# A change to a kernel

A Trainium2 kernel in Tile for eight cores. Each change is traced through the code before it is run; then its result is given, and at the end why.

## The inputs

From the reference program:

~~~python
D_MODEL = 1024
BATCH = 1
SEQ = 2048
DEPTH = 1
N_META = 16
ATT_HEAD_DIM = 128
ATT_HEADS = D_MODEL // ATT_HEAD_DIM
ATT_WIDTH = ATT_HEADS * ATT_HEAD_DIM
LRU_WIDTH = D_MODEL
LRU_BLOCK_DIM = 64
LRU_BLOCKS = LRU_WIDTH // LRU_BLOCK_DIM
MIX_WIDTH = ATT_WIDTH + LRU_WIDTH
IN_WIDTH = 4 * ATT_WIDTH + 2 * LRU_WIDTH
CONV_WIDTH = 4
LRU_C = 8.0
Q_BLOCK = 128
RMS_EPS = 1e-6
kernel_name = "hymba_stickbreak_rglru_hybrid"
_drawn_inputs = setup_float32
def setup_float32(seed: int = 0) -> dict:
    key = jax.random.key(0)
    ks = jax.random.split(key, 16)
    f32 = jnp.float32
    x = jax.random.normal(ks[0], (BATCH, SEQ, D_MODEL), f32)
    meta_tokens = jax.random.normal(ks[1], (N_META, D_MODEL), f32)
    pre_g = 1.0 + 0.02 * jax.random.normal(ks[2], (DEPTH, D_MODEL), f32)
    post_g = 1.0 + 0.02 * jax.random.normal(ks[3], (DEPTH, D_MODEL), f32)
    w_in = jax.random.normal(ks[4], (DEPTH, D_MODEL, IN_WIDTH), f32) * D_MODEL ** -0.5
    w_out = jax.random.normal(ks[5], (DEPTH, MIX_WIDTH, D_MODEL), f32) * MIX_WIDTH ** -0.5
    att_out_g = 1.0 + 0.02 * jax.random.normal(ks[6], (DEPTH, ATT_WIDTH), f32)
    lru_out_g = 1.0 + 0.02 * jax.random.normal(ks[7], (DEPTH, LRU_WIDTH), f32)
    conv_w = jax.random.normal(ks[8], (DEPTH, CONV_WIDTH, LRU_WIDTH), f32) * CONV_WIDTH ** -0.5
    conv_b = 0.1 * jax.random.normal(ks[9], (DEPTH, LRU_WIDTH), f32)
    gate_a_w = jax.random.normal(ks[10], (DEPTH, LRU_BLOCKS, LRU_BLOCK_DIM, LRU_BLOCK_DIM), f32) * LRU_BLOCK_DIM ** -0.5
    gate_a_b = 0.1 * jax.random.normal(ks[11], (DEPTH, LRU_WIDTH), f32)
    gate_x_w = jax.random.normal(ks[12], (DEPTH, LRU_BLOCKS, LRU_BLOCK_DIM, LRU_BLOCK_DIM), f32) * LRU_BLOCK_DIM ** -0.5
    gate_x_b = 0.1 * jax.random.normal(ks[13], (DEPTH, LRU_WIDTH), f32)
    a_c = jax.random.uniform(ks[14], (DEPTH, LRU_WIDTH), f32, 0.9, 0.999)
    a0 = a_c ** (1.0 / LRU_C)
    lru_lambda = jnp.log(a0) - jnp.log1p(-a0)
    return {"x": x, "meta_tokens": meta_tokens, "pre_g": pre_g, "post_g": post_g,
            "w_in": w_in, "w_out": w_out, "att_out_g": att_out_g, "lru_out_g": lru_out_g,
            "conv_w": conv_w, "conv_b": conv_b, "gate_a_w": gate_a_w, "gate_a_b": gate_a_b,
            "gate_x_w": gate_x_w, "gate_x_b": gate_x_b, "lru_lambda": lru_lambda}
def setup_float32(seed=0):
    import zlib
    import numpy as np
    out = dict(_drawn_inputs(seed))
    spreads = {}
    factors = {'pre_g': 2.768,
     'post_g': 4.242,
     'att_out_g': 5.473,
     'lru_out_g': 5.939,
     'gate_a_b': 5.026,
     'gate_x_b': 3.06}
    for name, (base, spread) in spreads.items():
        noise = np.random.default_rng([zlib.crc32(name.encode()), seed]).standard_normal(out[name].shape)
        drawn = base * np.exp(spread * noise) if base else spread * noise
        out[name] = __import__('jax').numpy.asarray(drawn.astype(out[name].dtype))
    for name, factor in factors.items():
        out[name] = (out[name] * factor).astype(out[name].dtype)
    return out
def setup_inputs():
    return {k: jnp.asarray(v).astype(jnp.bfloat16) for k, v in setup_float32(0).items()}
~~~

## The kernel

This version passes the check below.

~~~python
import ml_dtypes
import numpy as np
import concourse.bass as bass
from concourse import mybir
F32 = mybir.dt.float32
BF = mybir.dt.bfloat16
A = mybir.ActivationFunctionType
O = mybir.AluOpType
AX = mybir.AxisListType
ALL = ("core_a", "core_b", "hbm")
G = [list(range(8))]
EPS = 1e-6
NWARM = 12
SCALE = float(1.0 / np.sqrt(128.0).astype(np.float32))
def input_shard_spec():
    return {
        "conv_w": (None, None, ALL),
        "conv_b": (None, ALL),
        "gate_a_b": (None, ALL),
        "gate_x_b": (None, ALL),
        "lru_lambda": (None, ALL),
        "att_out_g": (None, ALL),
        "lru_out_g": (None, ALL),
        "gate_a_w": (None, ALL, None, None),
        "gate_x_w": (None, ALL, None, None),
    }
PIECES = ((0, 4), (4, 2), (6, 1), (7, 1))
def shape_of(p):
    T = 32 * PIECES[p][1]
    return T, 128 // T, 8 * T
COL = {1: 0, 2: 512, 3: 768}
def piece_of(i):
    j = i // 2
    p = next(p for p, (a, n) in enumerate(PIECES) if j < a + n)
    return p, 4 * (i % 2), 32 * (j - PIECES[p][0])
def kernel(tc, ins, outs):
    nc = tc.nc
    out = outs[0][0]
    x = ins["x"][0]
    with (
        tc.sbuf_pool(name="const", bufs=1) as cp,
        tc.sbuf_pool(name="work", bufs=2) as wp,
        tc.psum_pool(name="ps", bufs=2) as ps,
    ):
        ident_d = nc.inline_tensor(np.eye(128).astype(ml_dtypes.bfloat16), name="ident_d")
        qi = np.arange(128)
        mask_np = np.where(qi[None, :] < qi[:, None], 0.0, -1e30).astype(ml_dtypes.bfloat16)
        mask_d = nc.inline_tensor(mask_np, name="mask_d")
        same = [qi[None, :] % t == qi[:, None] % t for t in (64, 32)]
        gm_d = nc.inline_tensor(np.concatenate(same, axis=1).astype(np.float32), name="gm_d")
        pid = nc.sync.partition_id()
        xloc = cp.tile([128, 4, 1024], BF, name="xloc", tag="rt")
        ident = cp.tile([128, 128], BF, name="ident")
        for b, n in ((0, 1), (1, 1), (2, 2)):
            nc.scalar.dma_start(
                out=xloc[:, b : b + n], in_=x[128 * b : 128 * (b + n), :].rearrange("(b p) d -> p b d", p=128)
            )
            if b == 0:
                nc.scalar.dma_start(out=ident[:], in_=ident_d[:])
        rows = cp.tile([32, 128], BF, name="rows")
        nc.vector.memset(rows[:], 0.0)
        nc.scalar.dma_start(out=rows[0:8, :], in_=ins["pre_g"][0].rearrange("(a p) -> a p", p=128))
        xres0 = cp.tile([128, 1024], BF, name="xres0")
        xres1 = cp.tile([128, 1024], BF, name="xres1")
        xown = [xres0[:]] + [xres1[:, COL[p] : COL[p] + shape_of(p)[2]] for p in (1, 2, 3)]
        def load_own(p):
            T, G_, N = shape_of(p)
            for j in range(PIECES[p][1]):
                for g in range(G_):
                    k = g * T + 32 * j
                    nc.sync.dma_start(
                        out=xown[p][k : k + 32, :],
                        in_=x[bass.ds(pid * 32 + 256 * (PIECES[p][0] + j), 32), g * N : g * N + N],
                    )
        prow = cp.tile([32, 128], BF, name="prow")
        nc.vector.memset(prow[:], 0.0)
        nc.gpsimd.dma_start(out=prow[8:12, :], in_=ins["conv_w"][0])
        for j, n in enumerate(["conv_b", "gate_a_b", "gate_x_b", "lru_lambda", "att_out_g", "lru_out_g"]):
            nc.gpsimd.dma_start(out=prow[12 + j : 13 + j, :], in_=ins[n][:, :])
        win = cp.tile([128, 8, 6, 128], BF, name="win")
        wv = ins["w_in"][0].rearrange("(a p) c -> p a c", p=128)
        def load_win(g):
            nc.sync.dma_start(out=win[:, :, g, :], in_=wv[:, :, bass.ds(pid * 128 + g * 1024, 128)])
        xg2 = wp.tile([128, 2048], BF, name="xg2", tag="yl")
        xg = xg2[:, 0:1024]
        nc.sync.dma_start(out=xg, in_=x[bass.ds(pid * 128 + 512, 128), :])
        load_win(0)
        load_win(1)
        xsh2 = wp.tile([128, 2048], BF, name="xsh2", tag="yl")
        xsh, xsh_h = xsh2[:, 0:1024], xsh2[:, 1024:1536]
        nc.sync.dma_start(out=xsh, in_=x[bass.ds((pid // 2) * 128 + 1536, 128), :])
        nc.sync.dma_start(out=xsh_h, in_=x[bass.ds((pid // 2) * 128 + 1536, 128), bass.ds((pid % 2) * 512, 512)])
        xm = wp.tile([16, 1024], BF, name="xm", tag="om", bufs=4)
        nc.sync.dma_start(out=xm[:, 0:1024], in_=ins["meta_tokens"][:, :])
        load_win(2)
        load_win(3)
        load_win(4)
        load_win(5)
        mask = cp.tile([128, 128], BF, name="mask")
        nc.sync.dma_start(out=mask[:], in_=mask_d[:])
        gw = {}
        for n in ("gate_a_w", "gate_x_w"):
            t = cp.tile([128, 128], BF, name=n)
            nc.vector.memset(t[:], 0.0)
            nc.sync.dma_start(out=t[0:64, 0:64], in_=ins[n][0, 0])
            nc.sync.dma_start(out=t[64:128, 64:128], in_=ins[n][0, 1])
            gw[n] = t
        for p in range(4):
            load_own(p)
        pg = cp.tile([128, 1024], BF, name="pg")
        nc.sync.dma_start(out=pg[:], in_=ins["post_g"][0:1, :].broadcast_to([128, 1024]))
        mhalf = cp.tile([128, 1], F32, name="mhalf")
        nc.vector.memset(mhalf[:], -0.5)
        eps8 = cp.tile([128, 1], F32, name="eps8")
        nc.vector.memset(eps8[:], EPS / 8)
        epsv = cp.tile([128, 1], F32, name="epsv")
        nc.vector.memset(epsv[:], EPS)
        ones = cp.tile([128, 1], BF, name="ones")
        nc.vector.memset(ones[:], 1.0)
        u03 = cp.tile([128, 2, 4096], BF, name="u03", tag="u03")
        u0 = u03[:, 0].rearrange("p (a b t) -> p a b t", a=8, b=4)
        ag = [
            cp.tile([128, 8, 8, 128], BF, name="ag0", tag="ag0")[:],
            u03[:, 1].rearrange("p (r a t) -> p r a t", r=8, a=4),
        ]
        uTm = cp.tile([128, 8, 128], BF, name="uTm")
        nc.gpsimd.memset(uTm[:], 0.0)
        def rstd(msum, q):
            r = wp.tile([128, 1], F32, name="rs_r", tag="rs_r", bufs=4)
            nc.gpsimd.tensor_tensor(out=r[q, :], in0=msum, in1=mhalf[q, :], op=O.pow)
            return r
        def norm_sq(src, n, on_act=True):
            sq = wp.tile([n, 1024], BF, name="sq", tag="sq")
            ss = wp.tile([n, 1], F32, name="ss", tag="ss", bufs=4)
            if on_act:
                nc.scalar.activation(sq[:], src, A.Square, accum_out=ss[:])
            else:
                nc.vector.scalar_tensor_tensor(
                    out=sq[:], in0=src, scalar=1.0, in1=src, op0=O.mult, op1=O.mult, accum_out=ss[:]
                )
            return ss
        def norm_root(ss, n):
            r = wp.tile([n, 1], F32, name="nr", tag="nr", bufs=4)
            nc.scalar.activation(r[:], ss[:], A.Sqrt, scale=1.0 / 1024.0, bias=epsv[0:n, :])
            return r
        def norm_x(src, r, n, na=8):
            nc.vector.reciprocal(out=r[:], in_=r[:])
            xs = wp.tile([n, 1024], BF, name="xs", tag="xs")
            nc.vector.tensor_scalar(out=xs[:, 0 : na * 128], in0=src, scalar1=r[:, 0:1], scalar2=None, op0=O.mult)
            pt = ps.tile([128, 8, 128], BF, name="pt", tag="wT")
            for a in range(na):
                nc.tensor.transpose(pt[:, a, 0:n], xs[:, a * 128 : (a + 1) * 128], ident[0:n, 0:n])
            return pt
        def norm_out(pt, dst, n, na=8):
            nc.vector.tensor_copy(out=dst, in_=pt[:, 0:na, 0:n])
        def gather(p, un):
            with tc.collective(replica_groups=G, shared_outs=[ag[p]], sems=1, stream=f"ag{p}") as cc:
                inc = cc.remote_dma_broadcast_einops(
                    ag[p].rearrange("p r a t -> p r (a t)"),
                    un[:].rearrange("p a t -> p (a t)"),
                    remote_sem=cc.sems[0],
                    repeat="R p f -> S p R f",
                )
                cc.wait_inc(cc.sems[0], inc, acquire=[ag[p]])
        preg = cp.tile([128, 8], BF, name="preg")
        def scale_win(g, eng):
            eng.tensor_tensor(
                out=win[:, :, g, :],
                in0=win[:, :, g, :],
                in1=preg[:].unsqueeze(2).broadcast_to([128, 8, 128]),
                op=O.mult,
            )
        prm = cp.tile([128, 32], F32, name="prm")
        conv_b, ga_b, gx_b, lam, att_g, lru_g = (prm[:, 12 + j : 13 + j] for j in range(6))
        cdiag = cp.tile([128, 4, 128], BF, name="cdiag")
        c8 = cp.tile([128, 1], F32, name="c8")
        c8n = cp.tile([128, 1], F32, name="c8n")
        sp = cp.tile([128, 1], F32, name="sp")
        def params():
            prm_ps = ps.tile([128, 32], BF, name="prm_ps", tag="mm")
            nc.tensor.transpose(prm_ps[:], prow[:], ident[0:32, 0:32])
            nc.vector.tensor_copy(out=prm[:], in_=prm_ps[:])
            nc.vector.tensor_scalar(out=sp[:], in0=lam, scalar1=-1.0, scalar2=None, op0=O.mult)
            nc.vector.tensor_tensor(out=sp[:], in0=sp[:], in1=lam, op=O.max)
            nc.scalar.activation(sp[:], sp[:], A.Sigmoid)
            nc.scalar.activation(sp[:], sp[:], A.Ln)
            nc.vector.scalar_tensor_tensor(out=sp[:], in0=lam, scalar=0.0, in1=sp[:], op0=O.min, op1=O.add)
            nc.vector.tensor_scalar(out=c8[:], in0=sp[:], scalar1=-8.0, scalar2=None, op0=O.mult)
            nc.vector.tensor_scalar(out=c8n[:], in0=sp[:], scalar1=8.0, scalar2=None, op0=O.mult)
            for j in range(4):
                nc.vector.tensor_scalar(
                    out=cdiag[:, j], in0=ident[:], scalar1=prm[:, 8 + j : 9 + j], scalar2=None, op0=O.mult
                )
        wout = cp.tile([128, 16, 1024], BF, name="wout")
        wo = ins["w_out"][0].rearrange("(a p) c -> p a c", p=128)
        def load_wout():
            for h in range(2):
                nc.vector.tensor_copy(out=wout[:, 8 * h, 0:2], in_=ag[1][:, 7, 3, 126:128])
                nc.sync.dma_start(out=wout[:, h * 8 : (h + 1) * 8], in_=wo[:, h * 8 : (h + 1) * 8])
        NP = 17 * 128
        kT = cp.tile([128, NP], BF, name="kT")
        qT = cp.tile([128, 2048], BF, name="qT")
        v = cp.tile([128, 17, 128], BF, name="v")
        ga = cp.tile([128, 2048], BF, name="ga")
        gl = cp.tile([128, 2048], BF, name="gl")
        xl = cp.tile([128, 4 + 2064], BF, name="xl")
        nc.vector.memset(xl[:, 0:3], 0.0)
        def u(g, a):
            if g == 0:
                return u0[:, a]
            if g == 3:
                return ag[1][:, a // 4 :: 2, a % 4, :]
            return ag[0][:, 4 * (g - 1) : 4 * g, a, :]
        def ub(g, b, a):
            if g == 0:
                return u0[:, a, b]
            if g == 3:
                return ag[1][:, 2 * b + a // 4, a % 4, :]
            return ag[0][:, 4 * (g - 1) + b, a, :]
        def proj(which, g, use):
            p = ps.tile([128, 512], F32, name="mm", tag="mm")
            for a in range(8):
                nc.tensor.matmul(p[:], lhsT=win[:, a, which, :], rhs=u(g, a), start=a == 0, stop=a == 7)
                if a % 2 == 1 and a < 7:
                    yield
            use(p)
            yield
        def proj_meta(which):
            p = ps.tile([128, 16], F32, name="mm", tag="mm")
            for a in range(8):
                nc.tensor.matmul(p[:], lhsT=win[:, a, which, :], rhs=uTm[:, a, 112:128], start=a == 0, stop=a == 7)
            return p
        def proj_q(g):
            cp_ = nc.scalar.copy if g < 3 else nc.vector.tensor_copy
            return proj(0, g, lambda p: cp_(qT[:, g * 512 : (g + 1) * 512], p[:]))
        def proj_k(g):
            cp_ = nc.scalar.copy if g < 3 else nc.vector.tensor_copy
            return proj(1, g, lambda p: cp_(kT[:, 128 + g * 512 : 128 + (g + 1) * 512], p[:]))
        def proj_x(g):
            return proj(4, g, lambda p: nc.scalar.copy(xl[:, 19 + g * 512 : 19 + (g + 1) * 512], p[:]))
        def proj_v(g):
            p = ps.tile([128, 4, 128], F32, name="mm", tag="mm")
            for b in range(4):
                for a in range(8):
                    nc.tensor.matmul(p[:, b], lhsT=ub(g, b, a), rhs=win[:, a, 2, :], start=a == 0, stop=a == 7)
                if b < 3:
                    yield
            nc.vector.tensor_copy(out=v[:, 1 + 4 * g : 5 + 4 * g], in_=p[:])
            yield
        def gate(which, g, dst, gvec):
            def use(p):
                s = wp.tile([128, 512], BF, name="sg", tag="sg")
                nc.scalar.activation(s[:], p[:], A.Sigmoid)
                nc.vector.scalar_tensor_tensor(
                    out=dst[:, g * 512 : (g + 1) * 512], in0=p[:], scalar=gvec, in1=s[:], op0=O.mult, op1=O.mult
                )
            return proj(which, g, use)
        def gate_a(g):
            return gate(3, g, ga, att_g)
        def gate_l(g):
            return gate(5, g, gl, lru_g)
        mA = [cp.tile([128, 8, 16 * n + 1], F32, name=f"mA{p}") for p, (_, n) in enumerate(PIECES)]
        mL = [cp.tile([128, 8, 65 + 2 * p], F32, name=f"mL{p}") for p in range(2)]
        class Unit:
            def __init__(self, i, hi, first):
                self.i, self.hi, self.first = i, hi, first
                self.c1 = hi // 128
                self.c0 = max(0, self.c1 - 8)
                self.last = self.c0 == 0
        def units_of(i):
            hi, first = 128 * (i + 2), True
            while hi > 0:
                yield Unit(i, hi, first)
                hi, first = hi - 1024, False
        carry = {}
        def stage_z(U):
            i, hi, base = U.i, U.hi, U.c0 * 128
            prev = None if U.first else carry[i]
            w = U.w = wp.tile([128, 1024], BF, name="w", tag="w", bufs=5)
            if U.last:
                nc.gpsimd.memset(w[:, 0:112], 0.0)
            P = wp.tile([128, 1026], F32, name="P", tag="P", bufs=3)
            n1 = hi - base
            if prev is None:
                nc.gpsimd.memset(P[:, n1 : n1 + 1], 1.0)
            else:
                (nc.vector if i == 15 and U.last else nc.gpsimd).tensor_copy(out=P[:, n1 : n1 + 1], in_=prev)
            for s in range(2):
                lo = max(112, base, hi - 512)
                n, l = hi - lo, lo - base
                if n <= 0:
                    break
                om = wp.tile([128, 520], F32, name="om", tag="om", bufs=4)
                z = ps.tile([128, 512], F32, name="z", tag="z")
                diag = U.first and s == 0
                nc.tensor.matmul(z[:, 0:n], lhsT=qT[:, i * 128 : (i + 1) * 128], rhs=kT[:, lo:hi], start=True, stop=not diag)
                if diag:
                    nc.tensor.matmul(z[:, n - 128 : n], lhsT=ident[:], rhs=mask[:], start=False, stop=True)
                nc.scalar.activation(om[:, 0:n], z[:, 0:n], A.Sigmoid, scale=-SCALE)
                nc.vector.tensor_tensor_scan(
                    out=P[:, l : l + n][:, ::-1],
                    data0=om[:, 0:n][:, ::-1],
                    data1=om[:, 0:n][:, ::-1],
                    initial=1.0 if prev is None else prev,
                    op0=O.mult,
                    op1=O.min,
                )
                eng = nc.vector if i == 15 and (U.last or (s == 1 and not U.first)) else nc.gpsimd
                eng.tensor_tensor(out=w[:, l : l + n], in0=P[:, l + 1 : l + n + 1], in1=P[:, l : l + n], op=O.subtract)
                prev = P[:, l : l + 1]
                hi = lo
            carry[i] = prev
        def stage_t(U):
            n = U.c1 - U.c0
            pt = ps.tile([128, 8, 128], BF, name="wT_ps", tag="wT")
            for c in range(n):
                nc.tensor.transpose(pt[:, c], U.w[:, c * 128 : (c + 1) * 128], ident[:])
            U.wt = wp.tile([128, 8, 128], BF, name="wt", tag="wt", bufs=3)
            if U.i == 15 and n == 8 and not U.first:
                nc.vector.tensor_copy(out=U.wt[:, 0:4], in_=pt[:, 0:4])
                nc.scalar.copy(U.wt[:, 4:8], pt[:, 4:8])
            elif U.i >= 12 and (U.i < 15 or U.first):
                nc.scalar.copy(U.wt[:, 0:n], pt[:, 0:n])
            else:
                nc.vector.tensor_copy(out=U.wt[:, 0:n], in_=pt[:, 0:n])
        oacc = {}
        def stage_v(U):
            i, n = U.i, U.c1 - U.c0
            if U.first:
                oacc[i] = ps.tile([128, 128], F32, name="o", tag="o")
            o = oacc[i]
            for c in range(n):
                nc.tensor.matmul(
                    o[:], lhsT=v[:, U.c0 + c], rhs=U.wt[:, c], start=U.first and c == 0, stop=U.last and c == n - 1
                )
            if U.last:
                finish(o[:], i)
        pending = []
        def finish(o_ap, i):
            p, s0, t0 = piece_of(i)
            m = mA[p]
            T2 = 16 * PIECES[p][1]
            sq = wp.tile([128, 128], BF, name="osq", tag="osq")
            nc.scalar.activation(sq[:], o_ap, A.Square, scale=1.0 / 32.0)
            nc.vector.tensor_tensor(
                out=m[:, s0 : s0 + 4, t0 // 2 : t0 // 2 + 16].bitcast(BF),
                in0=o_ap.rearrange("p (k t) -> p k t", k=4),
                in1=ga[:, i * 128 : (i + 1) * 128].rearrange("p (k t) -> p k t", k=4),
                op=O.mult,
            )
            if i % 2 == 1 and i // 2 in [j for j, _ in PIECES[:3]]:
                announce(rA[p], m)
            if i == 13:
                nc.vector.tensor_copy(out=rA[3][:, 0, 0:1], in_=m[:, s0, t0 // 2 : t0 // 2 + 1])
            def sums():
                s = ps.tile([128, 4], F32, name="ss_ps", tag="o")
                T, G_, _ = shape_of(p)
                for g in range(G_):
                    q = slice(g * T + t0, g * T + t0 + 32)
                    for j in range(4):
                        nc.tensor.matmul(
                            s[q, j : j + 1],
                            lhsT=sq[:, j * 32 : (j + 1) * 32],
                            rhs=ones[:],
                            start=True,
                            stop=True,
                            tile_position=(0, q.start),
                        )
                rows_ = [slice(0, 128)] if T == 32 else [slice(g * T + t0, g * T + t0 + 32) for g in range(G_)]
                for q in rows_:
                    if i == 15:
                        nc.scalar.activation(m[q, s0 : s0 + 4, T2], s[q, 0:4], A.Identity, bias=eps8[:])
                    else:
                        nc.vector.tensor_scalar(out=m[q, s0 : s0 + 4, T2], in0=s[q, 0:4], scalar1=EPS / 8, scalar2=None, op0=O.add)
                if i % 2 == 1 and i // 2 in [j + n - 1 for j, n in PIECES]:
                    exchange(mA[p], rA[p], f"A{p}")
            pending.append(sums)
        def meta_k():
            p = proj_meta(1)
            nc.vector.tensor_copy(out=kT[:, 112:128], in_=p[:])
        def meta_x():
            p = proj_meta(4)
            nc.vector.tensor_copy(out=xl[:, 3:19], in_=p[:])
            yield
        def meta_v():
            p = ps.tile([128, 128], F32, name="mm", tag="mm")
            for a in range(8):
                nc.tensor.matmul(p[:], lhsT=uTm[:, a, :], rhs=win[:, a, 2, :], start=a == 0, stop=a == 7)
            nc.vector.tensor_copy(out=v[:, 0], in_=p[:])
        rt = cp.tile([128, 2064], F32, name="rt", tag="rt")
        it = cp.tile([128, 2064], BF, name="it")
        xc = cp.tile([128, 2064], BF, name="xc")
        av = cp.tile([128, 2064], F32, name="av")
        def lru_pieces(g):
            return ([(0, 16)] if g == 0 else []) + [(16 + g * 512, 512)]
        def lru_conv(g):
            for lo, n in lru_pieces(g):
                p = ps.tile([128, 512], F32, name="mm", tag="mm")
                for j in range(4):
                    nc.tensor.matmul(p[:, 0:n], lhsT=cdiag[:, j], rhs=xl[:, lo + j : lo + j + n], start=j == 0, stop=j == 3)
                nc.scalar.activation(xc[:, lo : lo + n], p[:, 0:n], A.Identity, bias=conv_b)
                yield
        def lru_gate(g):
            for lo, n in lru_pieces(g):
                for nm, dst, b in (("gate_a_w", av, ga_b), ("gate_x_w", it, gx_b)):
                    p = ps.tile([128, 512], F32, name="mm", tag="mm")
                    nc.tensor.matmul(p[:, 0:n], lhsT=gw[nm][:], rhs=xc[:, lo : lo + n], start=True, stop=True)
                    nc.scalar.activation(dst[:, lo : lo + n], p[:, 0:n], A.Sigmoid, bias=b)
                    if dst is av and n == 512:
                        yield
                nc.scalar.activation(rt[:, lo : lo + n], av[:, lo : lo + n], A.Tanh, scale=c8[:, 0:1])
                nc.gpsimd.tensor_tensor(out=it[:, lo : lo + n], in0=it[:, lo : lo + n], in1=xc[:, lo : lo + n], op=O.mult)
                yield
        def lru_core():
            sl = [slice(j * 520, min(j * 520 + 520, 2064)) for j in range(4)]
            nc.scalar.activation(av[:], av[:], A.Exp, scale=c8n[:, 0:1])
            yield
            for c in sl:
                a2 = wp.tile([128, 520], F32, name="a2", tag="om", bufs=4)
                N = c.stop - c.start
                if c.start < 1040:
                    nc.scalar.activation(a2[:, 0:N], av[:, c], A.Square)
                else:
                    nc.gpsimd.tensor_tensor(out=a2[:, 0:N], in0=av[:, c], in1=av[:, c], op=O.mult)
                nc.vector.scalar_tensor_tensor(
                    out=rt[:, c], in0=a2[:, 0:N], scalar=1.0, in1=rt[:, c], op0=O.add, op1=O.mult
                )
                yield
            nc.scalar.activation(rt[:], rt[:], A.Sqrt)
            tb = wp.tile([128, 1], F32, name="warm", tag="warm", bufs=1)
            nc.scalar.activation(tb[:], rt[:, 2063:2064], A.Sigmoid)
            yield
            fin = lru_finish(0)
            for c in sl:
                eng = nc.gpsimd if c.start else nc.vector
                eng.tensor_tensor(out=rt[:, c], in0=rt[:, c], in1=it[:, c], op=O.mult)
                nc.vector.tensor_tensor_scan(
                    out=rt[:, c],
                    data0=av[:, c],
                    data1=rt[:, c],
                    initial=0.0 if c.start == 0 else rt[:, c.start - 1 : c.start],
                    op0=O.mult,
                    op1=O.add,
                )
                if c.start >= 520:
                    next(fin, 0)
                yield
            yield from fin
        def lru_finish(p):
            yield
            m = mL[p]
            sq = wp.tile([128, 1024], BF, name="lsq", tag="sq")
            c = p * 1024
            h = rt[:, 16 + c : 16 + c + 1024].rearrange("p (j s t) -> p j s t", j=4, t=32)
            nc.scalar.activation(sq[:].rearrange("p (s j t) -> p j s t", j=4, t=32), h, A.Square, scale=1.0 / 32.0)
            for j in range(4):
                nc.gpsimd.tensor_tensor(
                    out=m[:, :, 16 * j : 16 * j + 16].bitcast(BF),
                    in0=h[:, j],
                    in1=gl[:, c + 256 * j : c + 256 * j + 256].rearrange("p (s t) -> p s t", t=32),
                    op=O.mult,
                )
            announce(rL[p], m)
            yield
            s = ps.tile([128, 8, 3], F32, name="ss_ps", tag="mm" if p else "z")
            if p == 0:
                for i in range(8):
                    nc.tensor.matmul(
                        s[:, i, 0:1], lhsT=sq[:, i * 128 : (i + 1) * 128], rhs=ones[:], start=True, stop=True
                    )
                nc.vector.tensor_scalar(out=m[:, :, 64], in0=s[:, :, 0], scalar1=EPS / 8, scalar2=None, op0=O.add)
            else:
                for i in range(8):
                    for k in (1, 2, 3):
                        T, G_, _ = shape_of(k)
                        o = i * 128 + 32 * (PIECES[k][0] - 4)
                        for g in range(G_):
                            nc.tensor.matmul(
                                s[g * T : g * T + T, i, k - 1 : k],
                                lhsT=sq[:, o : o + T],
                                rhs=ones[:],
                                start=True,
                                stop=True,
                                tile_position=(0, g * T),
                            )
                nc.vector.tensor_scalar(out=m[:, :, 64:67], in0=s[:], scalar1=EPS / 8, scalar2=None, op0=O.add)
            exchange(m, rL[p], f"L{p}")
            yield
        rA = [cp.tile([128, 8, 16 * n + 1], F32, name=f"rA{p}") for p, (_, n) in enumerate(PIECES)]
        rL = [cp.tile([128, 8, 65 + 2 * p], F32, name=f"rL{p}") for p in range(2)]
        def announce(r, m):
            nc.vector.tensor_copy(out=r[:, 0, 0:1], in_=m[:, 0, 0:1])
        def exchange(m, r, name):
            with tc.collective(replica_groups=G, shared_outs=[r[:]], sems=1, stream=name) as cc:
                inc = cc.remote_dma_broadcast_einops(r[:], m[:], remote_sem=cc.sems[0], rearrange="R p S f -> S p R f")
                cc.wait_inc(cc.sems[0], inc, acquire=[r[:]])
        ALLP = slice(0, 128)
        def scale_of(r, col):
            ss = wp.tile([128, 1], F32, name="tot", tag="tot")
            nc.vector.tensor_reduce(out=ss[:], in_=r[:, :, col], axis=AX.X, op=O.add)
            return rstd(ss[:], ALLP)
        ys = {}
        fins = {}
        lates = {}
        def load_late():
            t = cp.tile([128, 2068], BF, name="late", tag="xl")
            lates[1], lates[2] = t[:, 0:512], t[:, 512:768]
            lates[3] = lates[2]
            gm = t[:, 768:1280].bitcast(F32)
            lates["gm"] = {64: gm[:, 0:128], 32: gm[:, 128:256]}
            nc.sync.dma_start(out=gm, in_=gm_d[:])
            for p in (1, 2):
                T, G_, N = shape_of(p)
                for g in range(G_):
                    nc.sync.dma_start(
                        out=lates[p][g * T : g * T + T, :],
                        in_=ins["post_g"][0:1, g * N : g * N + N].broadcast_to([T, N]),
                    )
        def y_of(p):
            i = min(p, 1)
            if i not in ys:
                ys[i] = wp.tile([128, 1024], F32, name=f"y{i}", tag="yl")
            return ys[i][:] if p == 0 else ys[i][:, COL[p] : COL[p] + shape_of(p)[2]]
        def out_mm(pl, r, off, p, w0, c0, n):
            T, G_, N = shape_of(p)
            for s in range(8):
                for g in range(G_):
                    nc.tensor.matmul(
                        pl[g * T : g * T + T, 0:n],
                        lhsT=r[:, s, off : off + T // 2].bitcast(BF),
                        rhs=wout[:, w0 + s, g * N + c0 : g * N + c0 + n],
                        start=s == 0,
                        stop=s == 7,
                        **({} if G_ == 1 else dict(tile_position=(0, g * T))),
                    )
                if s % 2 == 1 and s < 7 and (n == 512 or s == 3):
                    yield
        def out_first(p, r, w0, col):
            with tc.high_priority():
                rs = scale_of(r, col)
            y = y_of(p)
            for c0 in (0, 512):
                pl = ps.tile([128, 512], F32, name="mm", tag="mm")
                yield from out_mm(pl, r, 0, p, w0, c0, 512)
                with tc.high_priority():
                    nc.vector.tensor_scalar(out=y[:, c0 : c0 + 512], in0=pl[:], scalar1=rs[:, 0:1], scalar2=None, op0=O.mult)
                yield
        def out_lru1():
            r = rL[1]
            with tc.high_priority():
                lates["rsa"] = scale_of(rA[1], 32)
                tot = wp.tile([128, 3], F32, name="tot3", tag="tot3", bufs=1)
                nc.vector.tensor_reduce(
                    out=tot[:], in_=r[:, :, 64:67].rearrange("p s k -> p k s"), axis=AX.X, op=O.add
                )
                rs = wp.tile([128, 3], F32, name="rs3", tag="rs3", bufs=1)
                nc.gpsimd.tensor_tensor(out=rs[:], in0=tot[:], in1=mhalf[:].broadcast_to([128, 3]), op=O.pow)
            pb = ps.tile([128, 512], F32, name="mm", tag="mm")
            yield from out_mm(pb, r, 0, 1, 8, 0, 512)
            with tc.high_priority():
                nc.scalar.activation(y_of(1), pb[:], A.Copy, scale=rs[:, 0:1])
            yield
            pc = ps.tile([128, 512], F32, name="mm", tag="mm")
            yield from out_mm(pc[:, 0:256], r, 32, 2, 8, 0, 256)
            yield
            yield from out_mm(pc[:, 256:512], r, 48, 3, 8, 0, 256)
            with tc.high_priority():
                nc.scalar.activation(y_of(2), pc[:, 0:256], A.Copy, scale=rs[:, 1:2])
                nc.scalar.activation(y_of(3), pc[:, 256:512], A.Copy, scale=rs[:, 2:3])
            yield
        def out_last(p, r, w0, col, wait=0):
            T, G_, N = shape_of(p)
            with tc.high_priority():
                rs = lates["rsa"] if p == 1 else scale_of(r, col)
            y = y_of(p)
            sq = wp.tile([128, 1024], BF, name="ysq", tag="sq")
            ss = wp.tile([128, 2], F32, name="yss", tag="yss")
            pgp = pg[:] if p == 0 else lates[p]
            for c0 in range(0, N, 512):
                n = min(512, N)
                cs = slice(c0, c0 + n)
                pl = ps.tile([128, 512], F32, name="mm", tag="mm")
                yield from out_mm(pl, r, 0, p, w0, c0, n)
                with tc.high_priority():
                    nc.vector.scalar_tensor_tensor(
                        out=y[:, cs], in0=pl[:, 0:n], scalar=rs[:, 0:1], in1=y[:, cs], op0=O.mult, op1=O.add
                    )
                    k = c0 // 512
                    nc.scalar.activation(sq[:, cs], y[:, cs], A.Square, scale=1.0 / 32.0, accum_out=ss[:, k : k + 1])
                    if G_ == 1:
                        nc.vector.tensor_tensor(out=y[:, cs], in0=y[:, cs], in1=pgp[:, cs], op=O.mult)
                yield
            m = wp.tile([128, 1], F32, name="ym", tag="rs_m")
            if G_ == 1:
                with tc.high_priority():
                    nc.vector.tensor_scalar(
                        out=m[:], in0=ss[:, 0:1], scalar1=ss[:, 1:2], scalar2=EPS, op0=O.add, op1=O.add
                    )
            else:
                for _ in range(wait):
                    yield
                tot = ps.tile([128, 4], F32, name="tot_ps", tag="z")
                nc.tensor.matmul(tot[:, 0:1], lhsT=lates["gm"][T], rhs=ss[:, 0:1], start=True, stop=True)
                with tc.high_priority():
                    nc.vector.tensor_scalar(out=m[:], in0=tot[:, 0:1], scalar1=EPS, scalar2=None, op0=O.add)
                    yg = y if p == 1 else ys[1][:, COL[p] - COL[2] : COL[p] - COL[2] + N]
                    nc.vector.tensor_tensor(out=yg, in0=y, in1=pgp, op=O.mult)
                    y = yg
            with tc.high_priority():
                r = wp.tile([128, 1], F32, name="yr", tag="rs_r", bufs=4)
                nc.gpsimd.tensor_tensor(out=r[:], in0=m[:], in1=mhalf[:], op=O.pow)
                rest = wp.tile([128, 1024], BF, name="res", tag="xs")
                res = rest[:, 0:N]
                nc.vector.scalar_tensor_tensor(out=res, in0=y, scalar=r[:, 0:1], in1=xown[p], op0=O.mult, op1=O.add)
                if min(p, 1) not in fins:
                    fins[min(p, 1)] = cp.tile([128, 8192], BF, name=f"fin{min(p, 1)}", tag=("ag0", "u03")[min(p, 1)])
                c = 0 if p == 0 else 8 * COL[p]
                fin = fins[min(p, 1)][:, c : c + 8 * N].rearrange("p (r d) -> p r d", r=8)
                halves = [slice(0, 64), slice(64, 128)] if p == 3 else [slice(0, 128)]
                for h in halves:
                    with tc.collective(replica_groups=G, shared_outs=[fin[h]], sems=1, stream=f"f{p}{h.start}") as cc:
                        inc = cc.remote_dma_broadcast_einops(
                            fin[h], res[h], remote_sem=cc.sems[0], repeat="R p f -> S p R f"
                        )
                        cc.wait_inc(cc.sems[0], inc, acquire=[fin[h]])
            j0, n = PIECES[p]
            for j in range(n):
                for g in range(G_):
                    k = g * T + 32 * j
                    nc.sync.dma_start(
                        out=out[256 * (j0 + j) : 256 * (j0 + j) + 256, g * N : g * N + N].rearrange("(r t) d -> t r d", t=32),
                        in_=fin[k : k + 32],
                    )
            yield
        def run(gens):
            for g in gens:
                for _ in g:
                    pass
        def sums_now():
            while pending:
                pending.pop(0)()
        def chain(*gs):
            for g in gs:
                yield from g
        def weave(a, b):
            for _ in a:
                yield
                if next(b, 0) is None:
                    yield
            yield from b
        def mix(a, *bs):
            for b in bs:
                for k, _ in enumerate(b):
                    yield
                    if k % 2 == 1:
                        next(a, 0)
            for _ in a:
                pass
        ENG = mybir.EngineType
        with tc.manual_schedule(engines={ENG.PE, ENG.Activation, ENG.DVE, ENG.Pool}):
            warm = wp.tile([128, 1], F32, name="warm", tag="warm", bufs=1)
            nc.scalar.activation(warm[:], epsv[:], A.Sqrt)
            dummy = wp.tile([128, 512], BF, name="dummy", tag="sg")
            nc.vector.memset(dummy[:], 0.0)
            wps = ps.tile([128, 512], F32, name="wps", tag="mm")
            for _ in range(NWARM):
                nc.tensor.matmul(wps[:], lhsT=dummy[:, 0:128], rhs=dummy[:], start=True, stop=True)
            L = [xloc[:, b] for b in range(4)]
            ss, r, pt = [None] * 4, [None] * 4, [None] * 4
            ss[0] = norm_sq(L[0], 128)
            ss[1] = norm_sq(L[1], 128, on_act=False)
            r[0] = norm_root(ss[0], 128)
            r[1] = norm_root(ss[1], 128)
            ss[2] = norm_sq(L[2], 128)
            r[2] = norm_root(ss[2], 128)
            prm_ps = ps.tile([128, 32], BF, name="prm_ps", tag="mm")
            nc.tensor.transpose(prm_ps[:], rows[:], ident[0:32, 0:32])
            pt[0] = norm_x(L[0], r[0], 128)
            pt[1] = norm_x(L[1], r[1], 128)
            nc.vector.tensor_copy(out=preg[:], in_=prm_ps[:, 0:8])
            scale_win(0, nc.gpsimd)
            norm_out(pt[0], u0[:, :, 0], 128)
            ss[3] = norm_sq(L[3], 128)
            r[3] = norm_root(ss[3], 128)
            pt[2] = norm_x(L[2], r[2], 128)
            norm_out(pt[1], u0[:, :, 1], 128)
            ssg = norm_sq(xg, 128)
            rg = norm_root(ssg, 128)
            pt[3] = norm_x(L[3], r[3], 128)
            norm_out(pt[2], u0[:, :, 2], 128)
            ptg = norm_x(xg, rg, 128)
            norm_out(pt[3], u0[:, :, 3], 128)
            un0 = wp.tile([128, 8, 128], BF, name="un", tag="wt", bufs=3)
            norm_out(ptg, un0[:], 128)
            gather(0, un0)
            scale_win(1, nc.gpsimd)
            ssh = norm_sq(xsh, 128)
            rh = norm_root(ssh, 128)
            ssm = norm_sq(xm[:, 0:1024], 16)
            rm = norm_root(ssm, 16)
            run([proj_q(0)])
            pth = norm_x(xsh_h, rh, 128, na=4)
            scale_win(2, nc.vector)
            un1 = wp.tile([128, 4, 128], BF, name="un", tag="wt", bufs=3)
            norm_out(pth, un1[:], 128, na=4)
            gather(1, un1)
            run([proj_k(0)])
            ptm = norm_x(xm[:, 0:1024], rm, 16)
            norm_out(ptm, uTm[:, :, 112:128], 16)
            scale_win(3, nc.gpsimd)
            run([proj_v(0)])
            params()
            meta_k()
            meta_v()
            scale_win(4, nc.gpsimd)
            scale_win(5, nc.gpsimd)
        load_wout()
        fill = [
            [gate_a(0), proj_q(1), proj_k(1), proj_v(1), gate_a(1)],
            [proj_q(2), proj_k(2), meta_x(), proj_x(0), proj_x(1), lru_conv(0)]
            + [weave(proj_v(2), chain(lru_gate(0), lru_conv(1))), weave(gate_a(2), lru_gate(1))],
            [proj_x(2), proj_x(3), weave(gate_l(0), chain(lru_conv(2), lru_conv(3)))]
            + [weave(gate_l(1), lru_gate(2)), weave(proj_q(3), lru_gate(3))],
            [lru_finish(1), out_last(0, rL[0], 8, 64), gate_a(3), out_lru1(), out_last(1, rA[1], 0, 32, 99)],
        ]
        COUNT = [20, 33, 26, 32]
        with tc.manual_schedule(engines={ENG.PE, ENG.SP}):
            LAG = 3
            units = [[U for i in range(4 * g, 4 * g + 4) for U in units_of(i)] for g in range(4)]
            flat = []
            for g in range(4):
                flow = (None for f in fill[g] for _ in f)
                n = len(units[g])
                done = 0
                for k, U in enumerate(units[g]):
                    flat.append(U)
                    want = (k + 1) * COUNT[g] // n
                    mid = (done + want) // 2
                    while done < mid and next(flow, 0) is None:
                        done += 1
                    old = flat[-1 - LAG] if len(flat) > LAG and not hasattr(flat[-1 - LAG], "wt") else None
                    if old:
                        stage_t(old)
                    stage_z(U)
                    if U is units[3][-1]:
                        run([flow])
                    while done < want and next(flow, 0) is None:
                        done += 1
                    sums_now()
                    if old:
                        stage_v(old)
                if g < 3:
                    for _ in flow:
                        pass
                if g == 2:
                    load_late()
                    block = mix(lru_core(), proj_k(3), proj_v(3), out_first(0, rA[0], 0, 64), gate_l(2), gate_l(3))
                    drain = flat[-LAG:]
                    late = None
                    for k, _ in enumerate(block):
                        if k % 4 == 2 and drain:
                            U = drain.pop(0)
                            stage_t(U)
                            late = U
                        if k % 4 == 0 and k > 2 and late is not None:
                            stage_v(late)
                            late = None
                            sums_now()
            wps = ps.tile([128, 512], F32, name="wps2", tag="mm")
            def keep(n):
                for _ in range(n):
                    nc.tensor.matmul(wps[:], lhsT=ident[:], rhs=wout[:, 0, 0:512], start=True, stop=True)
            a, b, c = flat[-LAG:]
            run([flow])
            stage_t(a)
            sums_now()
            keep(2)
            stage_t(b)
            stage_v(a)
            stage_t(c)
            keep(1)
            stage_v(b)
            stage_v(c)
            keep(1)
            with tc.high_priority():
                sums_now()
            late = out_last(2, rA[2], 0, 16)
            next(late)
            next(late)
            run([late])
            keep(5)
            run([out_last(3, rA[3], 0, 16)])
~~~

## The check

Each version is built for the chip and then run in the instruction-level simulator with its race detector on. The run must end, and the outputs must be finite and agree with the reference within bounds. A version can fail by a data race, a semaphore race, a deadlock, NaN or inf, wrong values, a read of memory that it has not written, or a refusal by the build. The simulator fills memory that was never written with NaN and refuses most reads of bytes that still belong to an earlier tile. Tile gives a tile its slot at its first write; tiles of one tag take their slots in the order in which the code first writes them, while other ready work may be reordered; a deadlock over slots is found when the kernel is built.

## Change 1, to the kernel above

~~~diff
--- before.py
+++ after.py
@@ -654,8 +654,6 @@
                     yield
                     if k % 2 == 1:
                         next(a, 0)
-            for _ in a:
-                pass
         ENG = mybir.EngineType
         with tc.manual_schedule(engines={ENG.PE, ENG.Activation, ENG.DVE, ENG.Pool}):
             warm = wp.tile([128, 1], F32, name="warm", tag="warm", bufs=1)
@@ -715,15 +713,16 @@
             scale_win(4, nc.gpsimd)
             scale_win(5, nc.gpsimd)
         load_wout()
+        core = lru_core()
         fill = [
             [gate_a(0), proj_q(1), proj_k(1), proj_v(1), gate_a(1)],
             [proj_q(2), proj_k(2), meta_x(), proj_x(0), proj_x(1), lru_conv(0)]
             + [weave(proj_v(2), chain(lru_gate(0), lru_conv(1))), weave(gate_a(2), lru_gate(1))],
             [proj_x(2), proj_x(3), weave(gate_l(0), chain(lru_conv(2), lru_conv(3)))]
             + [weave(gate_l(1), lru_gate(2)), weave(proj_q(3), lru_gate(3))],
-            [lru_finish(1), out_last(0, rL[0], 8, 64), gate_a(3), out_lru1(), out_last(1, rA[1], 0, 32, 99)],
+            [weave(gate_l(2), core), gate_l(3), lru_finish(1), out_last(0, rL[0], 8, 64), out_lru1(), out_last(1, rA[1], 0, 32, 99)],
         ]
-        COUNT = [20, 33, 26, 32]
+        COUNT = [20, 33, 26, 40]
         with tc.manual_schedule(engines={ENG.PE, ENG.SP}):
             LAG = 3
             units = [[U for i in range(4 * g, 4 * g + 4) for U in units_of(i)] for g in range(4)]
@@ -754,7 +753,7 @@
                         pass
                 if g == 2:
                     load_late()
-                    block = mix(lru_core(), proj_k(3), proj_v(3), out_first(0, rA[0], 0, 64), gate_l(2), gate_l(3))
+                    block = mix(core, proj_k(3), proj_v(3), out_first(0, rA[0], 0, 64), gate_a(3))
                     drain = flat[-LAG:]
                     late = None
                     for k, _ in enumerate(block):
~~~

### Trace

1. Hunks in order.
 - `mix` loses its final drain `for _ in a: pass`.
 - `core = lru_core()` becomes one named generator shared by two users.
 - `fill[3]` now begins with `weave(gate_l(2), core), gate_l(3)` and loses `gate_a(3)`.
 - `COUNT[3]` goes from 32 to 40.
 - `block` becomes `mix(core, proj_k(3), proj_v(3), out_first(0, ...), gate_a(3))`.
 - Buffers touched by order: `gl`, `ga`, `rt`, `mL[0]`, `rL[0]`, tags `mm`, `sg`, `sq`, `z`, and the late readers of `ag[0]` and `ag[1]`. No new tile, shape or operand.

2. How far does `core` get without the drain? `proj_k(3)` yields at a=1,3,5 and after `use`: 4. `proj_v(3)`: 4. `out_first`: twice (3+1): 8. `gate_a(3)`: 4. `mix` calls `next(a, 0)` at odd k, giving 2+2+4+2 = 10 advances. The last one happens when `block` is resumed after its 20th yield, and the consumer's `for` does resume it.

3. How many advances does `core` need? Call 1 issues Exp. Calls 2 to 5 issue the four `a2` slices (0, 520, 1040, 1560). Call 6 issues Sqrt. Calls 7 to 10 issue the multiply and scan per slice. `next(fin, 0)` fires in call 8 (stops at the bare `yield`), call 9 (squares, the `m` products, `announce`) and call 10 (sums and `exchange(m, rL[p], "L0")`). So 10 advances issue every instruction of `core`, and only the StopIteration remains. The removed drain had nothing left to do for this argument list.

4. Is the shared generator damaged between users? `mix` uses `next`, which does not close `core`. In `fill[3]`, `weave` calls `next(b, 0)`: `yield from fin` resumes `fin` past its last yield, both end, and 0 is returned. No extra yield follows, and the closing `yield from b` is empty. The weave therefore gives 4 yields.

5. Does `lru_finish(0)` read unwritten `gl`? It reads `gl[:, c + 256 * j : ...]` with c=0, columns 0 to 1023, which `gate_l(0)` and `gate_l(1)` write in `fill[2]`, and `for _ in flow: pass` drains that fill. Its `h` is `rt[16:1040]`; call 9 comes after slices 0, 520 and 1040 were scanned. Both are covered.

6. `lru_finish(1)` reads `gl[:, 1024:2048]` and `rt[16+1024:2064]`. `gate_l(2)` and `gate_l(3)` stand ahead of it in the same list, so the writes are traced first; the scan of slice 1560 was traced in the block. The order holds.

7. `ga[:, 1536:2048]` is read by `finish(12)` to `finish(15)`, all traced in group 3. `gate_a(3)` now writes it in the block of `g == 2`, earlier than before. Its operands are `win[..., 3, :]` and `ag[1]`, both long since written.

8. The moved `gate_l(2)` reads `ag[0][:, 4:8, a]`, and `fins[0]` takes tag `ag0`. Could a peer's remote write to `fin` land under that read? `fins[0]` is created in `out_last(0)`, after `gate_l(2)`, `gate_l(3)` and `lru_finish(1)`. The new tile's slot waits for the release of `ag[0]`, which depends on all its accessors, these matmuls included. The collective lists `shared_outs=[fin[h]]`, and peers wait for its ready signal. Likewise `gate_l(3)` reads `ag[1]` ahead of `fins[1]` (tag `u03`) in `out_last(1)`. The inside of `tc.collective` is not printed.

9. Drain of the three lagging units with a shorter block, 20 steps against 24: `stage_t` at k=2, 6, 10 and `stage_v` at k=4, 8, 12, followed by `sums_now()`. All three finish, so A1 is exchanged at k=12, before `out_lru1` reads `rA[1]`.

10. Flow count: 4+4+3+9+8 = 28, then `out_last(1)` with 4 and up to 99 waits. `COUNT` 40 spends about 8 waits. The old list was 3+9+4+8+4 = 28, with 4 waits. `run([flow])` at the last unit exhausts the rest, and exhausted `next(flow, 0)` returns 0, so nothing is dropped.

11. Slot deadlock? Within the flow, each `mm` tile is written and consumed before the next generator starts; `ss_ps` of `lru_finish(0)` is in `z`, as before. On PE, the sums of `lru_finish(1)` wait on scans whose inputs come from gates issued in `fill[2]`, with no later PE work among them. `out_last(0)` waits on L0, whose sends precede it on every core. No cycle appears.

12. Weighing: the count of ten advances matches ten needed, exactly, and every moved reader follows its writer. The riskiest access is `gate_l(2)` reading `ag[0]` shortly before `fin0` takes that slot; the list order with `gate_l(2)` ahead of `out_last(0, rL[0], 8, 64)` and the tile release close it. The forecast is a pass.

Verdict before the run: it passes the check (chance of passing: 90 in 100).

### Result

The version passed the check.

## Why change 1 passed

A near version read memory that it had not written, or went out of bounds:

~~~text
concourse.bass_interp.WorkerFailure: Worker process crashed during simulation: 1 (exit code 1), 2 (exit code 1), 3 (exit code 1), 5 (exit code 1), 6 (exit code 1), 7 (exit code 1), 8 (exit code 1)
Worker 1 raised RuntimeError: Attempt to read data for sbuf tensor ga_189 (id: 37) accessed memory that's uninitialized
(The other workers' errors are in this exception's `raised`, and on stderr.)
~~~

From that version to this one:

~~~diff
--- before.py
+++ after.py
@@ -721,7 +721,7 @@
             [proj_x(2), proj_x(3), weave(gate_l(0), chain(lru_conv(2), lru_conv(3)))]
             + [weave(gate_l(1), lru_gate(2)), weave(proj_q(3), lru_gate(3))],
-            [weave(gate_l(2), core), gate_l(3), lru_finish(1), out_last(0, rL[0], 8, 64), gate_a(3), out_lru1(), out_last(1, rA[1], 0, 32, 99)],
+            [weave(gate_l(2), core), gate_l(3), lru_finish(1), out_last(0, rL[0], 8, 64), out_lru1(), out_last(1, rA[1], 0, 32, 99)],
         ]
-        COUNT = [20, 33, 26, 44]
+        COUNT = [20, 33, 26, 40]
         with tc.manual_schedule(engines={ENG.PE, ENG.SP}):
             LAG = 3
@@ -754,5 +754,5 @@
                 if g == 2:
                     load_late()
-                    block = mix(core, proj_k(3), proj_v(3), out_first(0, rA[0], 0, 64))
+                    block = mix(core, proj_k(3), proj_v(3), out_first(0, rA[0], 0, 64), gate_a(3))
                     drain = flat[-LAG:]
                     late = None
~~~

The place most easily broken is `ga`. `finish(12)` reads `ga[:, 1536:1664]`, which only `gate_a(3)` writes. Group 3 has 2+2+2+3 = 9 units. With `LAG = 3`, the last unit of tile 12 (index 1) reaches `stage_v`, and so `finish(12)`, at k = 4. Tile makes a read wait only for writes traced before it, so the write must come before that read in program order. Here `gate_a(3)` stands in `block`, which is exhausted before group 3 begins, so no count can delay it past the read.

The near version left `gate_a(3)` in the fill. Its `block` had 4+4+8 = 16 yields, giving `core` 8 of its 10 advances, so `weave(gate_l(2), core)` gave 6 yields. Then 6+4+3+9 = 22 steps precede `gate_a(3)`, whose fourth step, 26, writes `ga`. At k = 4, `want` is 5·44//9 = 24, so `finish(12)` was traced two steps too early. The message names `ga_189` as uninitialized. Only `finish` reads `ga`, the earlier gates are drained with their own fills, and `finish(13)` comes at k = 6, where `want` is 7·44//9 = 34, so `finish(12)` is the reader.

The original kernel had 3+9+4 = 16 steps against 5·32//9 = 17, which protected it by one step. With 20 block yields, `core` gets exactly its 10 advances.

On a chip. No chip run of this version is shown, and a pass in the simulator leaves that open.

The trace in hindsight. The forecast was right. Step 7 decided it: `gate_a(3)` is issued in the block of `g == 2`, while `finish(12)` to `finish(14)` come in the loop of group 3 and `finish(15)` in the tail after it. Recounted against the code: ten advances for `core`, 20 block yields, four weave yields, 28 flow steps before `out_last(1)`, and drains at k = 2 to 12 all hold. Two details are false, and neither touches the verdict. Step 7 places `finish(15)` in group 3, but the last three units reach `stage_v` only after that loop, which is later still. Step 10 says that `COUNT` 40 spends about 8 waits: at the last unit `mid` is (35 + 40)//2 = 37, so 5 waits are paced before `run([flow])` takes the rest, and the old list had 2 by the same count, not 4. Step 8 rested partly on the inside of `tc.collective`, which is not printed; the pass settles that doubt for the simulator only, while the slot-cycle doubt of step 11 was settled when the kernel was built. The trace's closing choice of `ag[0]` as the riskiest access is weaker than `ga`, where the near version failed.

To carry over. When a producer moves between a block that always drains and a fill paced by `COUNT`, count the fill steps up to its final write against `want` at a first consumer in `stage_v` (against `mid` for one in `stage_z`), including the extra yields a partly advanced generator adds through `weave`.
